# Pairing two supersteps per V tile: regrouped Q/K/V/out views, larger loads, four-way V transposes, and a rewritten issue plan

A Trainium2 kernel in Tile, reviewed for correctness before it was run.

## The reference

~~~python
import numpy as np
def setup_inputs():
    batch, heads, seq, dim = 8, 12, 512, 64
    return {
        "Q": np.random.randn(batch, heads, seq, dim).astype(np.float32),
        "K": np.random.randn(batch, heads, seq, dim).astype(np.float32),
        "V": np.random.randn(batch, heads, seq, dim).astype(np.float32),
    }
def reference(Q: np.ndarray, K: np.ndarray, V: np.ndarray) -> np.ndarray:
    Q_norm = Q / (np.linalg.norm(Q, axis=-2, keepdims=True) + 1e-10)
    K_norm = K / (np.linalg.norm(K, axis=-2, keepdims=True) + 1e-10)
    attn = np.einsum('bhnd,bhne->bhde', Q_norm, K_norm)
    attn = np.exp(attn - np.max(attn, axis=-1, keepdims=True))
    attn = attn / (np.sum(attn, axis=-1, keepdims=True) + 1e-10)
    return np.einsum('bhnd,bhde->bhne', V, attn).astype(np.float32)
import numpy as _np_drawn
_drawn = setup_inputs
def setup_inputs():
    _np_drawn.random.seed(176970710)
    return _drawn()
~~~

## The kernel before

This version passed the check below.

~~~python
from contextlib import ExitStack
import concourse.bass as bass
import concourse.tile as tile
from concourse import bass_utils, mybir
from concourse._compat import with_exitstack
from concourse.masks import make_identity
F32 = mybir.dt.float32
BF16 = mybir.dt.bfloat16
AF = mybir.ActivationFunctionType
ALU = mybir.AluOpType
D = 64
T = 16
HU = 4
J = T // 2
LN_EXP = 6
LO, HI = slice(0, D), slice(D, 2 * D)
class Order:
    HOP = 0.10
    SLACK = 0.05
    QUEUE = 8
    FLIGHT = 2.0
    CHUNK, FETCH, FIRST = 256, 6.1, 190
    def __init__(self, size):
        self.pieces = {}
        self.size = size
    def add(self, key, engines, after, behind, rank, emit):
        after, behind = (tuple(a for a in x if a is not None) for x in (after, behind))
        self.pieces[key] = (engines, after, behind, rank, emit)
    def pause(self, begin, cost, n, done):
        k0, k1 = (self.count - self.FIRST) // self.CHUNK, (self.count + n - self.FIRST) // self.CHUNK
        wait = 0.0
        if k1 > k0 and k1 >= 0:
            at = begin + cost * (self.FIRST + self.CHUNK * k1 - self.count) / n
            wait = max(0.0, self.last + self.FETCH - at)
            if done:
                self.last = at + wait
        if done:
            self.count += n
        return wait
    def run(self):
        end, begun, free, landed, order = {}, {}, {}, [], []
        self.count, self.last = 0, -9.0
        engines_of = {k: p[0] for k, p in self.pieces.items()}
        todo = dict(self.pieces)
        while todo:
            best = []
            for key, (engines, after, behind, rank, _) in todo.items():
                if any(a not in end for a in after + behind):
                    continue
                ready = max([end[a] + self.HOP for a in after] + [begun[a] for a in behind], default=0.7)
                pick = None
                for eng, cost in engines.items():
                    begin = max(ready, free.get(eng, 0.7))
                    if eng == "DMA":
                        if len(landed) >= self.QUEUE:
                            begin = max(begin, landed[-self.QUEUE])
                        done = max(begin + self.FLIGHT, landed[-1] if landed else 0.0) + cost
                        busy = begin + 0.45
                    else:
                        cost, bias = cost if isinstance(cost, tuple) else (cost, 0.0)
                        if eng == "PE":
                            cost += self.pause(begin, cost, self.size(key), False)
                        done = busy = begin + cost
                        done += bias
                    if pick is None or done < pick[0]:
                        pick = (done, begin, busy, eng, done if eng == "DMA" else busy)
                best.append((pick[1], rank, key, pick))
            first = min(b[0] for b in best)
            begin, rank, key, (_, _, busy, eng, done) = min(
                (b for b in best if b[0] <= first + self.SLACK), key=lambda b: (b[1], b[0], str(b[2])))
            end[key] = done
            begun[key] = begin
            free[eng] = busy
            if eng == "DMA":
                landed.append(done)
            if eng == "PE":
                cost = engines_of[key]["PE"]
                self.pause(begin, cost, self.size(key), True)
            order.append((begin, len(order), key, eng))
            del todo[key]
        self.end = end
        self.order = sorted(order)
        return [(self.pieces[key][4], eng) for _, _, key, eng in self.order]
@with_exitstack
def kernel_body(
    ctx: ExitStack,
    tc: tile.TileContext,
    Q: bass.AP,
    K: bass.AP,
    V: bass.AP,
    out: bass.AP,
):
    nc = tc.nc
    B, H, N, _ = Q.shape
    assert N == 32 * T and Q.shape[3] == D
    U = B * H // HU
    S = U // 2
    TAIL = S - 1
    WIDE = U - 1
    BOTH = S - 8
    Qu = Q.rearrange("b h (p t) d -> (b h p) (t d)", t=T)
    Ku = K.rearrange("b h (p t) d -> (b h p) (t d)", t=T)
    Vu = V.rearrange("b h (p t) d -> (b h p) (t d)", t=T)
    Qw = Q.rearrange("b h (p j) d -> (b h p j d)", j=J).rearrange("(u m p x) -> u p m x", m=2, p=128, x=J * D)
    Kw = K.rearrange("b h (p j) d -> (b h p j d)", j=J).rearrange("(u m p x) -> u p m x", m=2, p=128, x=J * D)
    Of = out.rearrange("b h n d -> (b h n d)").rearrange("(s r i p x) -> s i p r x", r=2, i=2, p=128, x=J * D)
    ctx.enter_context(tc.manual_schedule())
    NB = dict(qk=4, v=4, vb=4, qkb=2, vt=2, so=11, sm=2, ab=4)
    const = ctx.enter_context(tc.tile_pool(name="const", bufs=1))
    qp = ctx.enter_context(tc.tile_pool(name="qp", bufs=NB["qk"]))
    vp = ctx.enter_context(tc.tile_pool(name="vp", bufs=NB["v"]))
    vbp = ctx.enter_context(tc.tile_pool(name="vbp", bufs=NB["vb"]))
    qkp = ctx.enter_context(tc.tile_pool(name="qkp", bufs=NB["qkb"]))
    vtp = ctx.enter_context(tc.tile_pool(name="vtp", bufs=NB["vt"]))
    sop = ctx.enter_context(tc.tile_pool(name="sop", bufs=NB["so"]))
    small = ctx.enter_context(tc.tile_pool(name="small", bufs=NB["sm"]))
    ps_v = ctx.enter_context(tc.tile_pool(name="ps_v", bufs=1, space=bass.MemoryType.PSUM))
    ps_l = ctx.enter_context(tc.tile_pool(name="ps_l", bufs=1, space=bass.MemoryType.PSUM))
    ps_o = ctx.enter_context(tc.tile_pool(name="ps_o", bufs=2, space=bass.MemoryType.PSUM))
    grams_only = ExitStack()
    ps_g = grams_only.enter_context(tc.tile_pool(name="ps_g", bufs=1, space=bass.MemoryType.PSUM))
    late = {}
    def late_pool():
        if not late:
            grams_only.close()
            late["p"] = ctx.enter_context(tc.tile_pool(name="ps_t", bufs=4, space=bass.MemoryType.PSUM))
        return late["p"]
    qk32, v32, vb, qkb, gram, scr, kq, n2, r8, kqs, rq, lg, ex, ab, vps, vt, po, so = ({} for _ in range(18))
    def copy(eng, o, i):
        if eng == "ACT":
            nc.scalar.copy(o, i)
        elif eng == "DVE":
            nc.vector.tensor_copy(o, i)
        else:
            nc.gpsimd.tensor_scalar(out=o, in0=i, scalar1=1.0, scalar2=0.0, op0=ALU.mult, op1=ALU.add)
    def load_qk(u, x):
        if x == 0:
            qk32[u] = qp.tile([128, 2, T, D], F32, name="qk32")
        if u < WIDE:
            nc.sync.dma_start(out=qk32[u][:, x], in_=(Qu, Ku)[x][u * 128:(u + 1) * 128])
        else:
            nc.sync.dma_start(out=qk32[u][:, x].rearrange("p (m j) d -> p m (j d)", m=2), in_=(Qw, Kw)[x][u])
    def load_v(u):
        v32[u] = vp.tile([128, T, D], F32, name="v32")
        nc.sync.dma_start(out=v32[u], in_=Vu[u * 128:(u + 1) * 128])
    def store(s, i, k=None):
        rows = slice(None) if k is None else slice(k * (J // 2), (k + 1) * (J // 2))
        o = Of[s, i].rearrange("p r (j d) -> p r j d", d=D)
        nc.sync.dma_start(out=o[:, :, rows], in_=so[s, i][:, :, rows])
    def cast_qk(u, x):
        if x == 0:
            qkb[u] = qkp.tile([128, T, 2 * D], BF16, name="qkb")
        nc.vector.tensor_copy(qkb[u][:, :, x * D:(x + 1) * D], qk32[u][:, x])
    def cast_v(eng, u):
        s, r = divmod(u, 2)
        if r == 0:
            vb[s] = vbp.tile([128, T, 2, D], BF16, name="vb")
        copy(eng, vb[s][:, :, r], v32[u])
    def grams(u):
        s, r = divmod(u, 2)
        if r == 0:
            gram[s] = ps_g.tile([128, HU, 2, 2, 2 * D], F32, name="gram")
        for t in range(T if u < WIDE else J):
            for h in range(HU):
                if u < WIDE:
                    x = qkb[u][32 * h:32 * (h + 1), t, :]
                else:
                    x = qkb[u][64 * (h % 2):64 * (h % 2 + 1), J * (h // 2) + t, :]
                nc.tensor.matmul(gram[s][:, h, r, 0], x, x, start=(t == 0), stop=(t == (T if u < WIDE else J) - 1))
    def squares(s, n):
        if n == 0:
            scr[s] = small.tile([128, 2 * HU, D], F32, name="scr")
        half = (LO, HI)[n]
        nc.vector.scalar_tensor_tensor(
            out=scr[s][half], in0=gram[s][half, :, :, 0, half].rearrange("p h r d -> p (h r) d"), scalar=1e-20,
            in1=eye2[half, None, :].to_broadcast([D, 2 * HU, D]), op0=ALU.add, op1=ALU.mult,
        )
    def cross(eng, s):
        kq[s] = small.tile([128, 2 * HU, D], F32, name="kq")
        copy(eng, kq[s][HI], gram[s][HI, :, :, 0, LO].rearrange("p h r d -> p (h r) d"))
    def sums(s):
        n2[s] = small.tile([128, 2 * HU], F32, name="n2")
        nc.vector.tensor_reduce(out=n2[s], in_=scr[s], axis=mybir.AxisListType.X, op=ALU.add)
    def powers(s):
        ln = small.tile([128, 2 * HU], F32, name="ln")
        r8[s] = small.tile([128, 2 * HU], F32, name="r8")
        nc.scalar.activation(ln, n2[s], AF.Ln)
        nc.scalar.activation(r8[s], ln, AF.Exp, scale=-0.5)
    def scale_k(eng, s):
        kqs[s] = small.tile([128, 2 * HU, D], F32, name="kqs")
        (nc.vector if eng == "DVE" else nc.gpsimd).tensor_tensor(
            out=kqs[s][HI], in0=kq[s][HI], in1=r8[s][HI, :, None].to_broadcast([D, 2 * HU, D]), op=ALU.mult,
        )
    def scales_q(s):
        rq[s] = small.tile([128, HU], F32, name="rq")
        nc.scalar.copy(rq[s][LO], r8[s][LO, 0::2])
        nc.scalar.copy(rq[s][HI], r8[s][LO, 1::2])
    def logits(s):
        l = lg[s] = ps_l.tile([128, HU, D], F32, name="lg")
        for h in range(HU):
            nc.tensor.transpose(l[:, h, :], kqs[s][HI, 2 * h:2 * h + 2].rearrange("p r d -> p (r d)"), eye2[HI])
    def exps(s):
        e = small.tile([128, HU, D], F32, name="ex")
        z = small.tile([128, HU], F32, name="esum")
        for h in range(HU):
            nc.scalar.activation(e[:, h, :], lg[s][:, h, :], AF.Exp, scale=rq[s][:, h:h + 1], accum_out=z[:, h:h + 1])
        ex[s] = (e, z)
    def normalise(s):
        e, z = ex[s]
        ri = small.tile([128, HU], F32, name="rinv")
        nc.vector.reciprocal(ri, z)
        a = ab[s] = abs_[s % NB["ab"]]
        for half in (LO, HI):
            nc.vector.tensor_tensor(
                out=a[half, :, half], in0=e[half], in1=ri[half, :, None].to_broadcast([D, HU, D]), op=ALU.mult,
            )
    def vtrans(s, k, c):
        cs = range(2) if c is None else (c,)
        if c is None:
            ps = vps[s, k, c] = ps_v.tile([128, 2, J // 2, 128], BF16, name="vps")
        else:
            ps = vps[s, k, c] = late_pool().tile([128, 1, J // 2, 128], BF16, name="vps")
        for n, c in enumerate(cs):
            for j in range(J // 2):
                t = J * c + k * (J // 2) + j
                nc.tensor.transpose(ps[:, n, j, :], vb[s][:, t].rearrange("p r d -> p (r d)"), identb)
    def vcopy(eng, s, k, c):
        if k == 0 and not c:
            vt[s] = vtp.tile([128, J, 128, 2], BF16, name="vt")
        o = vt[s][:, k * (J // 2):(k + 1) * (J // 2)].rearrange("p j x c -> p c j x")
        copy(eng, o if c is None else o[:, c:c + 1], vps[s, k, c])
    def outs(s, x):
        i, k = divmod(x, 2)
        po[s, x] = ps_o.tile([128, J // 2, 2, D], F32, name="po")
        for j in range(J // 2):
            for e in range(2):
                h = 2 * i + e
                w = vt[s][:, k * (J // 2) + j, 32 * h:32 * (h + 1), :].rearrange("p x c -> p (x c)")
                nc.tensor.matmul(po[s, x][e * D:(e + 1) * D, j].rearrange("p r d -> p (r d)"), w, ab[s][:, h, :])
    def ocopy(eng, s, x):
        i, k = divmod(x, 2)
        if k == 0:
            so[s, i] = sop.tile([128, 2, J, D], F32, name="so")
        o = so[s, i][:, :, k * (J // 2):(k + 1) * (J // 2)].rearrange("p r j d -> p j r d")
        copy(eng, o, po[s, x])
    nc.scalar.add_instruction(mybir.InstLoadActFuncSet(
        name=nc.get_next_instruction_name(), engine=mybir.EngineType.Activation, ins=[], outs=[], act_func_set_id=LN_EXP))
    ident = const.tile([128, 128], F32, name="ident")
    make_identity(nc, ident)
    identb = const.tile([128, 128], BF16, name="identb")
    nc.gpsimd.tensor_copy(identb, ident)
    eye2 = const.tile([128, D], F32, name="eye2")
    nc.gpsimd.tensor_tensor(out=eye2, in0=ident[:, :D], in1=ident[:, D:], op=ALU.add)
    abs_ = []
    for i in range(NB["ab"]):
        a = const.tile([128, HU, 2 * D], BF16, name=f"ab{i}")
        nc.vector.memset(a, 0.0)
        abs_.append(a)
    def size(key):
        if key[0] == "gr" and key[1] >= WIDE:
            return 64
        return 8 if key[0] == "vt" and key[-1] is not None else {"gr": 128, "lg": 8, "vt": 16, "ou": 16}[key[0]]
    plan = Order(size)
    X = 1.29
    R = dict(cq=4, gr=3.211, sq=1.1, kq=1.1, rd=5.393, pw=2.74, sc=3, rq=1, lg=1.5, ex=1.5, nm=1.394, cv=5, vt=1.1, vc=4.693, ou=1.326, oc=0.6)
    BIAS = dict(sc=-0.3, kq=-0.6, cv=-0.3, vc=1, oc=5)
    QK_PACE, V_FROM, V_PACE, ST_LAG = 0.5249, 0.1777, 1.0559, 0.6059
    def vt_end(s):
        return ("vt", s, 1, 1 if s >= TAIL else None) if s >= 0 else None
    def v_at(v):
        return V_FROM + V_PACE * v / U
    def piece(key, engines, after, behind, rank, fn, *args):
        if key[0] in ("cv", "vc", "oc", "kq", "sc"):
            plan.add(key, engines, after, behind, rank, lambda eng: fn(eng, *args))
        else:
            plan.add(key, engines, after, behind, rank, lambda eng: fn(*args))
    def back(kind, i, n, *rest):
        return (kind, i - n, *rest) if i - n >= 0 else None
    for u in range(U):
        s, r = divmod(u, 2)
        at = QK_PACE * u / U
        free = [back("cq", u, NB["qk"], 0), back("cq", u, NB["qk"], 1)]
        piece(("lq", u), {"DMA": X}, free, [back("lk", u, 1)], at, load_qk, u, 0)
        piece(("lk", u), {"DMA": X}, free, [("lq", u)], at, load_qk, u, 1)
        piece(("cq", u, 0), {"DVE": 0.72}, [("lq", u), back("gr", u, NB["qkb"])], [back("cq", u, 1, 1)], R["cq"] + 0.01 * u, cast_qk, u, 0)
        piece(("cq", u, 1), {"DVE": 0.72}, [("lk", u)], [("cq", u, 0)], R["cq"] + 0.01 * u, cast_qk, u, 1)
        piece(("gr", u), {"PE": 1.6}, [("cq", u, 0), ("cq", u, 1), back("kq", s, 1)], [back("gr", u, 1)], R["gr"] + 0.01 * u, grams, u)
    for s in range(S):
        SM = NB["sm"]
        piece(("sq", s, 0), {"DVE": 0.70}, [("gr", 2 * s), ("gr", 2 * s + 1), back("rd", s, SM)], [], R["sq"] + 0.01 * s, squares, s, 0)
        piece(("sq", s, 1), {"DVE": 0.70}, [("gr", 2 * s), ("gr", 2 * s + 1)], [("sq", s, 0)], R["sq"] + 0.01 * s, squares, s, 1)
        piece(("kq", s), {"ACT": 0.60, "DVE": (0.70, BIAS["kq"])}, [("sq", s, 0), ("sq", s, 1), back("sc", s, SM)], [], R["kq"] + 0.01 * s, cross, s)
        piece(("rd", s), {"DVE": 0.69}, [("sq", s, 0), ("sq", s, 1), back("pw", s, SM)], [], R["rd"] + 0.01 * s, sums, s)
        piece(("pw", s), {"ACT": 0.5}, [("rd", s), back("rq", s, SM), back("sc", s, SM)], [], R["pw"] + 0.01 * s, powers, s)
        piece(("sc", s), {"POOL": (1.04, BIAS["sc"]), "DVE": 1.2}, [("pw", s), ("kq", s), back("lg", s, SM)], [], R["sc"] + 0.01 * s, scale_k, s)
        piece(("rq", s), {"ACT": 0.45}, [("pw", s), back("ex", s, SM)], [], R["rq"] + 0.01 * s, scales_q, s)
        piece(("lg", s), {"PE": 0.6}, [("sc", s), back("ex", s, 1)], [], R["lg"] + 0.01 * s, logits, s)
        piece(("ex", s), {"ACT": 1.30}, [("lg", s), ("rq", s), back("nm", s, NB["sm"])], [], R["ex"] + 0.01 * s, exps, s)
        piece(("nm", s), {"DVE": 1.12}, [("ex", s)] + [back("ou", s, NB["ab"], x) for x in range(4)], [], R["nm"] + 0.01 * s, normalise, s)
    for v in range(U):
        s = v // 2
        piece(("lv", v), {"DMA": X}, [back("cv", v, NB["v"])], [back("lv", v, 1)], v_at(v), load_v, v)
        piece(("cv", v), {"POOL": 1.15, "DVE": (0.72, BIAS["cv"])} if s >= BOTH else {"POOL": 1.15},
              [("lv", v), vt_end(v // 2 - NB["vb"])], [back("cv", v, 1)], R["cv"] + 0.01 * v, cast_v, v)
    for s in range(S):
        t = s >= TAIL
        halves = [(k, c) for k in range(2) for c in ((0, 1) if t else (None,))]
        for n, (k, c) in enumerate(halves):
            if not t:
                wait = [("vc", s, 0, None) if k else back("vc", s, 1, 1, None)]
            else:
                wait = [("vc", s - 1, k, c) if s > TAIL else ("kq", S - 1)]
            order = [("vt", s, *halves[n - 1]) if n else ("vt", s - 1, 1, 1 if s > TAIL else None) if s else None]
            piece(("vt", s, k, c), {"PE": 0.6 if t else 0.8}, [("cv", 2 * s), ("cv", 2 * s + 1)] + wait, order, R["vt"] + 0.01 * s, vtrans, s, k, c)
            order = [("vc", s, *halves[n - 1])] if n else []
            copies = {"ACT": 0.74 if t else 1.31}
            if s >= BOTH:
                copies["DVE"] = (0.74 if t else 1.42, BIAS["vc"])
            piece(("vc", s, k, c), copies, [("vt", s, k, c)] + [back("ou", s, NB["vt"], x) for x in range(4)], order, R["vc"] + 0.01 * s, vcopy, s, k, c)
        for x in range(4):
            i, k = divmod(x, 2)
            n = 4 * s + x - 2
            wait = [("oc", n // 4, n % 4)] if n >= 0 else []
            order = [("ou", s, x - 1) if x else back("ou", s, 1, 3)]
            piece(("ou", s, x), {"PE": 0.5}, [("vc", s, *h) for h in halves if h[0] == k] + [("nm", s)] + wait, order, R["ou"] + 0.01 * s, outs, s, x)
            n = 2 * s + i - NB["so"]
            free = [("st", n // 2, n % 2)] if k == 0 and n >= 0 else []
            order = [("oc", s, x - 1) if x else back("oc", s, 1, 3)]
            piece(("oc", s, x), {"ACT": 0.6, "DVE": (0.68, BIAS["oc"])} if s >= BOTH else {"ACT": 0.6}, [("ou", s, x)] + free, order, R["oc"] + 0.01 * s, ocopy, s, x)
        for i in range(2):
            order = [("st", s, 0) if i else back("st", s, 1, 1)]
            if (s, i) == (S - 1, 1):
                piece(("sh", s, i), {"DMA": 0.67}, [("oc", s, 2)], order, v_at(2 * s + i) + ST_LAG, store, s, i, 0)
                piece(("st", s, i), {"DMA": 0.67}, [("oc", s, 3)], [("sh", s, i)], v_at(2 * s + i) + ST_LAG, store, s, i, 1)
            else:
                piece(("st", s, i), {"DMA": X}, [("oc", s, 2 * i), ("oc", s, 2 * i + 1)], order, v_at(2 * s + i) + ST_LAG, store, s, i)
    for emit, eng in plan.run():
        emit(eng)
_INS = ['Q', 'K', 'V']
_OUTS = [((8, 12, 512, 64), 'float32')]
def kernel(**inputs):
    import numpy as _np
    import concourse.bacc as _bacc
    import concourse.tile as _tile
    from concourse import mybir as _mybir
    from concourse.bass_utils import run_bass_kernel_spmd as _run
    nc = _bacc.Bacc("TRN2", target_bir_lowering=False, num_devices=1)
    arrays, args = {}, []
    for name in _INS:
        a = _np.ascontiguousarray(inputs[name])
        if a.dtype.kind in "iu":
            a = a.astype(_np.int64)
        arrays[f"in_{name}_dram"] = a
        args.append(nc.dram_tensor(f"in_{name}_dram", a.shape, _mybir.dt.from_np(a.dtype), kind="ExternalInput").ap())
    for i, (shape, dtype) in enumerate(_OUTS):
        dt = _mybir.dt.from_np(_np.dtype(dtype))
        args.append(nc.dram_tensor(f"out_{i}_dram", shape, dt, kind="ExternalOutput").ap())
    with _tile.TileContext(nc) as tc:
        kernel_body(tc, *args)
    r = _run(nc, [arrays], core_ids=[0])
    got = tuple(r.results[0][f"out_{i}_dram"] for i in range(len(_OUTS)))
    return got[0]
~~~

## The change

The change makes the transfers larger. One DMA now brings both units of a superstep for Q or K, and V is loaded eight heads at a time with 8 KiB per partition, 32 sequence rows to a partition. The V transposes and copies are reorganised per pair of supersteps `w`, interleaving four row groups so that each head still yields 64 contiguous weight columns. The head groups are permuted alike in the Q, K, V and output views. The plan's keys, slot dependencies and tuned ranks follow the new tiles, with split loads at the start and end and a short tail using the PSUM banks freed by the grams.

~~~diff
--- before.py
+++ after.py
@@ -94,19 +94,22 @@
     B, H, N, _ = Q.shape
     assert N == 32 * T and Q.shape[3] == D
     U = B * H // HU
     S = U // 2
-    TAIL = S - 1
+    W = S // 2
+    TAIL = 3
     WIDE = U - 1
-    BOTH = S - 8
-    Qu = Q.rearrange("b h (p t) d -> (b h p) (t d)", t=T)
-    Ku = K.rearrange("b h (p t) d -> (b h p) (t d)", t=T)
-    Vu = V.rearrange("b h (p t) d -> (b h p) (t d)", t=T)
+    ONE = 2
+    BOTH = S - 2
+    Qu = Q.rearrange("b h (p t) d -> (b h p) (t d)", t=T).rearrange("(w r e p) x -> w e p r x", r=2, e=2, p=128)
+    Ku = K.rearrange("b h (p t) d -> (b h p) (t d)", t=T).rearrange("(w r e p) x -> w e p r x", r=2, e=2, p=128)
+    Vu = V.rearrange("b h (p t) d -> (b h p) (t d)", t=2 * T).rearrange("(w r p) x -> w r p x", r=2, p=128)
     Qw = Q.rearrange("b h (p j) d -> (b h p j d)", j=J).rearrange("(u m p x) -> u p m x", m=2, p=128, x=J * D)
     Kw = K.rearrange("b h (p j) d -> (b h p j d)", j=J).rearrange("(u m p x) -> u p m x", m=2, p=128, x=J * D)
-    Of = out.rearrange("b h n d -> (b h n d)").rearrange("(s r i p x) -> s i p r x", r=2, i=2, p=128, x=J * D)
+    Of = out.rearrange("b h n d -> (b h n d)").rearrange(
+        "(w r e i p x) -> w e i p r x", r=2, e=2, i=2, p=128, x=J * D)
     ctx.enter_context(tc.manual_schedule())
-    NB = dict(qk=4, v=4, vb=4, qkb=2, vt=2, so=11, sm=2, ab=4)
+    NB = dict(qk=3, v=3, vb=2, qkb=2, vt=2, so=12, sm=2, ab=4)
     const = ctx.enter_context(tc.tile_pool(name="const", bufs=1))
     qp = ctx.enter_context(tc.tile_pool(name="qp", bufs=NB["qk"]))
     vp = ctx.enter_context(tc.tile_pool(name="vp", bufs=NB["v"]))
     vbp = ctx.enter_context(tc.tile_pool(name="vbp", bufs=NB["vb"]))
@@ -132,31 +135,39 @@
         elif eng == "DVE":
             nc.vector.tensor_copy(o, i)
         else:
             nc.gpsimd.tensor_scalar(out=o, in0=i, scalar1=1.0, scalar2=0.0, op0=ALU.mult, op1=ALU.add)
-    def load_qk(u, x):
-        if x == 0:
-            qk32[u] = qp.tile([128, 2, T, D], F32, name="qk32")
-        if u < WIDE:
-            nc.sync.dma_start(out=qk32[u][:, x], in_=(Qu, Ku)[x][u * 128:(u + 1) * 128])
+    def load_qk(s, x, r):
+        w, e = divmod(s, 2)
+        if s not in qk32:
+            qk32[s] = qp.tile([128, 2, 2, T, D], F32, name="qk32")
+        if 2 * s + (r or 0) >= WIDE:
+            nc.sync.dma_start(out=qk32[s][:, x, r].rearrange("p (m j) d -> p m (j d)", m=2), in_=(Qw, Kw)[x][U - 1])
+        elif r is None:
+            nc.sync.dma_start(out=qk32[s][:, x].rearrange("p r t d -> p r (t d)"), in_=(Qu, Ku)[x][w, e])
         else:
-            nc.sync.dma_start(out=qk32[u][:, x].rearrange("p (m j) d -> p m (j d)", m=2), in_=(Qw, Kw)[x][u])
-    def load_v(u):
-        v32[u] = vp.tile([128, T, D], F32, name="v32")
-        nc.sync.dma_start(out=v32[u], in_=Vu[u * 128:(u + 1) * 128])
+            nc.sync.dma_start(out=qk32[s][:, x, r].rearrange("p t d -> p (t d)"), in_=(Qu, Ku)[x][w, e, :, r])
+    def load_v(w, r, c):
+        if (w, r) not in v32:
+            v32[w, r] = vp.tile([128, 2, T * D], F32, name="v32")
+        o, i = v32[w, r], Vu[w, r].rearrange("p (c x) -> p c x", c=2)
+        if c is None:
+            nc.sync.dma_start(out=o.rearrange("p c x -> p (c x)"), in_=Vu[w, r])
+        else:
+            nc.sync.dma_start(out=o[:, c], in_=i[:, c])
     def store(s, i, k=None):
         rows = slice(None) if k is None else slice(k * (J // 2), (k + 1) * (J // 2))
-        o = Of[s, i].rearrange("p r (j d) -> p r j d", d=D)
+        o = Of[s // 2, s % 2, i].rearrange("p r (j d) -> p r j d", d=D)
         nc.sync.dma_start(out=o[:, :, rows], in_=so[s, i][:, :, rows])
     def cast_qk(u, x):
+        s, r = divmod(u, 2)
         if x == 0:
             qkb[u] = qkp.tile([128, T, 2 * D], BF16, name="qkb")
-        nc.vector.tensor_copy(qkb[u][:, :, x * D:(x + 1) * D], qk32[u][:, x])
-    def cast_v(eng, u):
-        s, r = divmod(u, 2)
-        if r == 0:
-            vb[s] = vbp.tile([128, T, 2, D], BF16, name="vb")
-        copy(eng, vb[s][:, :, r], v32[u])
+        nc.vector.tensor_copy(qkb[u][:, :, x * D:(x + 1) * D], qk32[s][:, x, r])
+    def cast_v(eng, w, r, c):
+        if w not in vb:
+            vb[w] = vbp.tile([128, 2 * T, 2, D], BF16, name="vb")
+        copy(eng, vb[w][:, c * T:(c + 1) * T, r], v32[w, r][:, c].rearrange("p (t d) -> p t d", d=D))
     def grams(u):
         s, r = divmod(u, 2)
         if r == 0:
             gram[s] = ps_g.tile([128, HU, 2, 2, 2 * D], F32, name="gram")
@@ -213,31 +224,30 @@
         for half in (LO, HI):
             nc.vector.tensor_tensor(
                 out=a[half, :, half], in0=e[half], in1=ri[half, :, None].to_broadcast([D, HU, D]), op=ALU.mult,
             )
-    def vtrans(s, k, c):
-        cs = range(2) if c is None else (c,)
-        if c is None:
-            ps = vps[s, k, c] = ps_v.tile([128, 2, J // 2, 128], BF16, name="vps")
-        else:
-            ps = vps[s, k, c] = late_pool().tile([128, 1, J // 2, 128], BF16, name="vps")
-        for n, c in enumerate(cs):
-            for j in range(J // 2):
-                t = J * c + k * (J // 2) + j
-                nc.tensor.transpose(ps[:, n, j, :], vb[s][:, t].rearrange("p r d -> p (r d)"), identb)
-    def vcopy(eng, s, k, c):
-        if k == 0 and not c:
-            vt[s] = vtp.tile([128, J, 128, 2], BF16, name="vt")
-        o = vt[s][:, k * (J // 2):(k + 1) * (J // 2)].rearrange("p j x c -> p c j x")
-        copy(eng, o if c is None else o[:, c:c + 1], vps[s, k, c])
+    def vtrans(w, q, f):
+        js = range(2 * q, 2 * q + 2) if f is None else (2 * q + f,)
+        pool = ps_v if f is None else late_pool()
+        ps = vps[w, q, f] = pool.tile([128, 4, len(js), 128], BF16, name="vps")
+        for n, j in enumerate(js):
+            for c in range(4):
+                nc.tensor.transpose(ps[:, c, n, :], vb[w][:, J * c + j].rearrange("p r d -> p (r d)"), identb)
+    def vcopy(eng, w, q, f):
+        if w not in vt:
+            vt[w] = vtp.tile([128, J, 128, 4], BF16, name="vt")
+        o = vt[w][:, 2 * q:2 * q + 2] if f is None else vt[w][:, 2 * q + f:2 * q + f + 1]
+        copy(eng, o, vps[w, q, f].rearrange("p c j x -> p j x c"))
     def outs(s, x):
         i, k = divmod(x, 2)
+        w, half = divmod(s, 2)
         po[s, x] = ps_o.tile([128, J // 2, 2, D], F32, name="po")
         for j in range(J // 2):
             for e in range(2):
                 h = 2 * i + e
-                w = vt[s][:, k * (J // 2) + j, 32 * h:32 * (h + 1), :].rearrange("p x c -> p (x c)")
-                nc.tensor.matmul(po[s, x][e * D:(e + 1) * D, j].rearrange("p r d -> p (r d)"), w, ab[s][:, h, :])
+                x16 = slice(16 * (4 * half + h), 16 * (4 * half + h + 1))
+                v = vt[w][:, k * (J // 2) + j, x16, :].rearrange("p x c -> p (x c)")
+                nc.tensor.matmul(po[s, x][e * D:(e + 1) * D, j].rearrange("p r d -> p (r d)"), v, ab[s][:, h, :])
     def ocopy(eng, s, x):
         i, k = divmod(x, 2)
         if k == 0:
             so[s, i] = sop.tile([128, 2, J, D], F32, name="so")
@@ -261,13 +271,11 @@
             return 64
         return 8 if key[0] == "vt" and key[-1] is not None else {"gr": 128, "lg": 8, "vt": 16, "ou": 16}[key[0]]
     plan = Order(size)
     X = 1.29
-    R = dict(cq=4, gr=3.211, sq=1.1, kq=1.1, rd=5.393, pw=2.74, sc=3, rq=1, lg=1.5, ex=1.5, nm=1.394, cv=5, vt=1.1, vc=4.693, ou=1.326, oc=0.6)
-    BIAS = dict(sc=-0.3, kq=-0.6, cv=-0.3, vc=1, oc=5)
-    QK_PACE, V_FROM, V_PACE, ST_LAG = 0.5249, 0.1777, 1.0559, 0.6059
-    def vt_end(s):
-        return ("vt", s, 1, 1 if s >= TAIL else None) if s >= 0 else None
+    R = dict(cq=0.9, gr=4.521, sq=0.9, kq=0.9, rd=3, pw=1.253, sc=0.6, rq=5, lg=0.611, ex=1.1, nm=1.1, cv=3.926, vt=2.078, vc=0.6, ou=2.92, oc=0.6)
+    BIAS = dict(sc=-0.6, kq=-0.6, cv=2, vc=-0.6, oc=0.3)
+    QK_PACE, V_FROM, V_PACE, ST_LAG = 0.7483, 0.01, 0.9977, 0.8243
     def v_at(v):
         return V_FROM + V_PACE * v / U
     def piece(key, engines, after, behind, rank, fn, *args):
         if key[0] in ("cv", "vc", "oc", "kq", "sc"):
@@ -275,16 +283,25 @@
         else:
             plan.add(key, engines, after, behind, rank, lambda eng: fn(*args))
     def back(kind, i, n, *rest):
         return (kind, i - n, *rest) if i - n >= 0 else None
+    def parts(s):
+        return (0, 1) if s < ONE or s == S - 1 else (None,)
+    def loaded(x, s, r):
+        return ("l" + "qk"[x], s, r if len(parts(s)) == 2 else None)
+    last = None
+    for s in range(S):
+        free = [back("cq", 2 * s + r, 2 * NB["qk"], x) for r in range(2) for x in range(2)]
+        for r in parts(s):
+            at = QK_PACE * (2 * s + (r or 0)) / U
+            for x in range(2):
+                key = loaded(x, s, r)
+                piece(key, {"DMA": X if r is not None else 2 * X}, free, [last], at, load_qk, s, x, r)
+                last = key
     for u in range(U):
         s, r = divmod(u, 2)
-        at = QK_PACE * u / U
-        free = [back("cq", u, NB["qk"], 0), back("cq", u, NB["qk"], 1)]
-        piece(("lq", u), {"DMA": X}, free, [back("lk", u, 1)], at, load_qk, u, 0)
-        piece(("lk", u), {"DMA": X}, free, [("lq", u)], at, load_qk, u, 1)
-        piece(("cq", u, 0), {"DVE": 0.72}, [("lq", u), back("gr", u, NB["qkb"])], [back("cq", u, 1, 1)], R["cq"] + 0.01 * u, cast_qk, u, 0)
-        piece(("cq", u, 1), {"DVE": 0.72}, [("lk", u)], [("cq", u, 0)], R["cq"] + 0.01 * u, cast_qk, u, 1)
+        piece(("cq", u, 0), {"DVE": 0.72}, [loaded(0, s, r), back("gr", u, NB["qkb"])], [back("cq", u, 1, 1)], R["cq"] + 0.01 * u, cast_qk, u, 0)
+        piece(("cq", u, 1), {"DVE": 0.72}, [loaded(1, s, r)], [("cq", u, 0)], R["cq"] + 0.01 * u, cast_qk, u, 1)
         piece(("gr", u), {"PE": 1.6}, [("cq", u, 0), ("cq", u, 1), back("kq", s, 1)], [back("gr", u, 1)], R["gr"] + 0.01 * u, grams, u)
     for s in range(S):
         SM = NB["sm"]
         piece(("sq", s, 0), {"DVE": 0.70}, [("gr", 2 * s), ("gr", 2 * s + 1), back("rd", s, SM)], [], R["sq"] + 0.01 * s, squares, s, 0)
@@ -296,34 +313,45 @@
         piece(("rq", s), {"ACT": 0.45}, [("pw", s), back("ex", s, SM)], [], R["rq"] + 0.01 * s, scales_q, s)
         piece(("lg", s), {"PE": 0.6}, [("sc", s), back("ex", s, 1)], [], R["lg"] + 0.01 * s, logits, s)
         piece(("ex", s), {"ACT": 1.30}, [("lg", s), ("rq", s), back("nm", s, NB["sm"])], [], R["ex"] + 0.01 * s, exps, s)
         piece(("nm", s), {"DVE": 1.12}, [("ex", s)] + [back("ou", s, NB["ab"], x) for x in range(4)], [], R["nm"] + 0.01 * s, normalise, s)
-    for v in range(U):
-        s = v // 2
-        piece(("lv", v), {"DMA": X}, [back("cv", v, NB["v"])], [back("lv", v, 1)], v_at(v), load_v, v)
-        piece(("cv", v), {"POOL": 1.15, "DVE": (0.72, BIAS["cv"])} if s >= BOTH else {"POOL": 1.15},
-              [("lv", v), vt_end(v // 2 - NB["vb"])], [back("cv", v, 1)], R["cv"] + 0.01 * v, cast_v, v)
+    def turns(w):
+        return [(q, f) for q in range(4) for f in ((0, 1) if w == W - 1 and q >= TAIL else (None,))]
+    last, turned = None, None
+    for w in range(W):
+        both = 2 * w >= BOTH
+        for r in range(2):
+            halves = (0, 1) if (w, r) == (W - 1, 1) else (None,)
+            n = 2 * w + r - NB["v"]
+            for c in halves:
+                free = [("cv", n // 2, n % 2, h) for h in range(2)] if n >= 0 else []
+                piece(("lv", w, r, c), {"DMA": X if c is not None else 2 * X}, free, [last], v_at(4 * w + 2 * r + (c or 0)), load_v, w, r, c)
+                last = ("lv", w, r, c)
+            for c in range(2):
+                free = [("vt", w - NB["vb"], *t) for t in turns(w - NB["vb"])] if w >= NB["vb"] else []
+                piece(("cv", w, r, c), {"POOL": 1.15, "DVE": (0.72, BIAS["cv"])} if both else {"POOL": 1.15},
+                      [("lv", w, r, c if len(halves) == 2 else None)] + free, [("cv", w, r, 0)] if c else [], R["cv"] + 0.01 * (4 * w + 2 * r + c), cast_v, w, r, c)
+        for n, (q, f) in enumerate(turns(w)):
+            if f is None:
+                before = turns(w)[n - 1] if n else turns(w - 1)[-1] if w else None
+                wait = [("vc", w if n else w - 1, *before)] if before else []
+            else:
+                wait = [("kq", S - 1)] + ([("vc", w, *turns(w)[n - 4])] if n >= 4 and turns(w)[n - 4][1] is not None else [])
+            piece(("vt", w, q, f), {"PE": 0.6 if f is not None else 0.8}, [("cv", w, r, c) for r in range(2) for c in range(2)] + wait, [turned],
+                  R["vt"] + 0.02 * w, vtrans, w, q, f)
+            turned = ("vt", w, q, f)
+            copies = {"ACT": 0.74 if f is not None else 1.31}
+            if both:
+                copies["DVE"] = (0.74 if f is not None else 1.42, BIAS["vc"])
+            free = [("ou", 2 * (w - NB["vt"]) + e, x) for e in range(2) for x in range(4)] if w >= NB["vt"] else []
+            piece(("vc", w, q, f), copies, [("vt", w, q, f)] + free, [("vc", w, *turns(w)[n - 1])] if n else [], R["vc"] + 0.02 * w, vcopy, w, q, f)
     for s in range(S):
-        t = s >= TAIL
-        halves = [(k, c) for k in range(2) for c in ((0, 1) if t else (None,))]
-        for n, (k, c) in enumerate(halves):
-            if not t:
-                wait = [("vc", s, 0, None) if k else back("vc", s, 1, 1, None)]
-            else:
-                wait = [("vc", s - 1, k, c) if s > TAIL else ("kq", S - 1)]
-            order = [("vt", s, *halves[n - 1]) if n else ("vt", s - 1, 1, 1 if s > TAIL else None) if s else None]
-            piece(("vt", s, k, c), {"PE": 0.6 if t else 0.8}, [("cv", 2 * s), ("cv", 2 * s + 1)] + wait, order, R["vt"] + 0.01 * s, vtrans, s, k, c)
-            order = [("vc", s, *halves[n - 1])] if n else []
-            copies = {"ACT": 0.74 if t else 1.31}
-            if s >= BOTH:
-                copies["DVE"] = (0.74 if t else 1.42, BIAS["vc"])
-            piece(("vc", s, k, c), copies, [("vt", s, k, c)] + [back("ou", s, NB["vt"], x) for x in range(4)], order, R["vc"] + 0.01 * s, vcopy, s, k, c)
         for x in range(4):
             i, k = divmod(x, 2)
             n = 4 * s + x - 2
             wait = [("oc", n // 4, n % 4)] if n >= 0 else []
             order = [("ou", s, x - 1) if x else back("ou", s, 1, 3)]
-            piece(("ou", s, x), {"PE": 0.5}, [("vc", s, *h) for h in halves if h[0] == k] + [("nm", s)] + wait, order, R["ou"] + 0.01 * s, outs, s, x)
+            piece(("ou", s, x), {"PE": 0.5}, [("vc", s // 2, *t) for t in turns(s // 2) if t[0] // 2 == k] + [("nm", s)] + wait, order, R["ou"] + 0.01 * s, outs, s, x)
             n = 2 * s + i - NB["so"]
             free = [("st", n // 2, n % 2)] if k == 0 and n >= 0 else []
             order = [("oc", s, x - 1) if x else back("oc", s, 1, 3)]
             piece(("oc", s, x), {"ACT": 0.6, "DVE": (0.68, BIAS["oc"])} if s >= BOTH else {"ACT": 0.6}, [("ou", s, x)] + free, order, R["oc"] + 0.01 * s, ocopy, s, x)
~~~

## The check

The check is the build for the chip, then a run in the instruction-level simulator with its race detector on. The run must end, and the outputs must be finite and agree with the reference within bounds. The ways it can end:

A. it passes
B. a data race: two accesses to the same memory (SBUF, PSUM or DRAM) that nothing orders, a PSUM bank conflict among them
C. a semaphore race: a wait that different increments can meet, or an increment or clear that is not ordered with a wait and can change what the wait sees
D. deadlock or hang: instructions wait on each other for ever, whether the build finds the cycle, the simulator stops, or the run times out
E. NaN or inf turns up in an output or on the way
F. wrong values: finite, but they differ from the reference by more than the check allows
G. a read of memory that was never written or still holds another tile's data, or an access out of bounds
H. the build refuses the kernel: no space, an operand or instruction that the hardware rules do not allow, or a check of the builder such as low-precision accumulation
I. the chip stops the program with an error

## The review, before the run

**Index mapping (largest risk).** U=24, S=12, W=6.
- `Qu`/`Ku` use `(w r e p) x -> w e p r x`, so unit (s=2w+e, r) is head group 4w+2r+e.
- `Vu` has 1536 rows of 2048. Row p of `Vu[w, r]` is head 8(2w+r)+p//16, so half 0/1 is group 4w+2r+half. `outs` takes `w, half = divmod(s, 2)`, which agrees.
- `Of` uses `(w r e i p x)`, the same group.
- The wide unit is s=11, r=1, group 20+2+1=23. `Qw[U - 1]` is that group, and `parts(11)` is split, so r=1 takes the wide branch and r=0 does not.

**Row order.** V partition x of a head holds rows 32x+t with t=8c+j. `vtrans` reads `vb[w][:, J * c + j]`, at most index 31. `vcopy` stores (j, x, c), so weight column m=4x+c stands for row 32x+8c+j = 8m+j. The output wants partition 64e+m, row j: they match. The slice `x16` ends at 128, and 16×4 gives 64 contiguous columns. The (r d) partitions meet the block-diagonal `ab[s]` with the same r.

**Shapes.** `qk32[s][:, x]` flattens to [128,2,1024], as does `Qu[w, e]`. The cast is [128,16,64] on both sides. `vcopy` is [128,2,128,4] on both sides, or [128,1,128,4] in the tail.

**Space.** SBUF per partition is about 48 (qk) + 24 (v) + 16 (vb) + 8 (qkb) + 16 (vt) + 48 (so) + 14 (small) + 5 (const) = 179 KiB. The Trainium skill's "SBUF — State Buffer" page gives about 208 KiB usable. PSUM is vps 1, lg 1, po 2, gram 4: eight banks. The new vps is 4·2·128 bf16 = 2 KiB, exactly one bank; the tail tile is 1 KiB.

**Slot reuse against the plan.** Tile supplies the semaphores, so the plan must only emit each slot's old users before its new first write.
- qk (3): the loads wait on `back("cq", 2 * s + r, 2 * NB["qk"], x)`, all four casts of s-3.
- v (3): `lv` waits on both casts of tile n-3.
- vb (2): every `cv` waits on all turns of `vt` w-2.
- vt (2): every `vc` waits on eight `ou` pieces of w-2.
- so (12): n = 2s+i-12, waiting on `st`.
- ps_v (1): each normal turn waits on the previous turn's `vc`, across w too.
- po (2), gram, small and ab keep their old rules.

**Tail.** `turns(5)` is (0,None),(1,None),(2,None),(3,0),(3,1). Only the last two call `late_pool()`, and both wait on `("kq", S - 1)`. That key follows both `sq` pieces and all grams, so the gram pool closes after its last reader. Two tiles in four slots need no reuse.

**Plan completeness.** Every referenced key exists: `loaded` yields None or r just as `parts` does, `lv(5,1,·)` is split for both producer and consumer, and `ou` selects turns with `t[0] // 2 == k`. A missing key would leave `best` empty and stop the build. Dependencies run from w to w-1 or w-2, or from s to s-1 through s-4, or for `so` to s-6, with no cycle. `end` holds `busy` for engines, so the negative biases affect only the engine choice; sorting by begin stays topological.

**Uninitialised reads.** `vt` turns wait on all four casts, covering 32×2 slabs of `vb`. Each `ou` waits on the turns that write its four j rows.

**PSUM and numerics.** Each transpose writes an aligned 256-byte run and each `outs` matmul is complete in itself, so no accumulation group spans others. bf16 rounding is as before.

**Least trusted.** `vps[w, q, f].rearrange(...)` and `o.rearrange("p c x -> p (c x)")` act on a bare tile, where the earlier code always sliced first. If tiles lacked that method the build would stop. Bare tiles are already passed as operands and sliced like access patterns, so this probably works. After that comes the unordered `cv` sequence across r and w, which the load order and ranks keep monotone.

Chances: A 88%, B 2%, C 1%, D 2%, E 1%, F 2%, G 1%, H 3%, I 0%.

Forecast: A

## The result

The version passed the check. It also gave the right result on a Trainium2 chip.

## Why

**Head groups.** The three input views and the output view must name the same heads. For superstep s = 2w+e and unit r, `"(w r e p) x -> w e p r x"` picks head group 4w+2r+e for Q and K. `Of`, with `"(w r e i p x)"`, writes that group. V is read eight heads at a time: `Vu[w, r]` holds groups 4w+2r and 4w+2r+1, sixteen partitions to a head. `outs` picks between them with `w, half = divmod(s, 2)`, so `half` equals e. The wide unit is s = 11, r = 1, which is group 20+2+1 = 23, and the load reads `(Qw, Kw)[x][U - 1]`. Swapping r and e in the Q, K or output view alone would combine or store data of different heads and give finite wrong numbers (not run).

**Row order.** Slab t = 8c+j on V partition x of a head is sequence row 32x+8c+j. `vcopy` rearranges `"p c j x -> p j x c"`, so weight column 4x+c stands for row 8(4x+c)+j. `Of` wants row 8m+j on partition 64e'+m, with e' the head within the pair. The two agree. Storing c before x within each head's 64 columns would put column 16c+x there, and rows would be permuted within each head.

**SBUF slots.** Each new first write comes after the old tile's users in the plan:
- A Q/K load waits on `back("cq", 2 * s + r, 2 * NB["qk"], x)` for both r and both x: the four casts of superstep s-3, with three slots.
- A V load of tile 2w+r waits on both casts of tile 2w+r-3, with three slots.
- A `cv` waits on every turn of `vt` for w-2, with two `vb` slots. So in the plan at most two `vb` tiles are live at once.
- A `vc` waits on all eight `ou` pieces of w-2, with two `vt` slots.

Loads, casts and outputs are now counted in three units: u, s and w. The factor of two in `2 * NB["qk"]` and the range over `e` in the `ou` list are where a slip was easiest. Leaving `e` out would have let `vt` be rewritten in the plan while the odd superstep still had to read it (not run).

**PSUM.** The normal `vps` tile is 4·2·128 bf16 values, 2 KiB, exactly one bank. `ps_v` has one slot, and each normal turn waits on the `vc` of the turn before, including the last turn of w-1. With `lg`, two `po` and four gram banks, all eight are taken. In the last w only turns (3,0) and (3,1) call `late_pool()`. Both wait on `("kq", S - 1)`, which follows both `sq` pieces of s = 11, which follow the last grams. The gram pool is therefore closed after its last reader has been emitted. The two late tiles use two of four slots, so they need no reuse rule.

**Transposes.** Each one writes 128 adjacent bf16 values, an even run starting on a 4-byte boundary. The Trainium skill's "PSUM — Partial Sum Buffer" page says that in this form every element lands at its own address. It also says that such a transpose clears the bank's bits, which is harmless because no accumulation is open in that bank.

**Build.** `rearrange` on whole tiles, as in `vps[w, q, f].rearrange(...)`, was accepted, since the version built and ran.

**Not settled.** No run leaves out any one wait, so it is not shown which waits are necessary and which Tile would have supplied by itself. The order the plan produced, the error margin and the effect on speed are not shown.

## On a chip

A simulator pass alone may leave open how the chip's PSUM treats the two-byte transposes, which by the Trainium skill's PSUM page write in pairs of slots; the code keeps every run even and aligned. Here that gap is narrowed, because the result states that this version also gave the right answer on a Trainium2 chip. Nothing shown tells how many chip runs there were or how timing varied between them.

## The review in hindsight

The forecast was right. The deciding steps were the two index traces: the group number 4w+2r+e carried through Q, K, V and `Of`, and "weight column m=4x+c stands for row 32x+8c+j = 8m+j". Together with the slot list and the tail's wait on `("kq", S - 1)`, they cover the main places where regrouping could have gone wrong.

One step was weaker than it needed to be. The review left "the unordered `cv` sequence across r and w" as a doubt and leaned on "the load order and ranks" to keep it monotone. Ranks are only preferences. The after-list bounds the number of live tiles without them: `free = [("vt", w - NB["vb"], *t) for t in turns(w - NB["vb"])]` admits at most two live `vb` tiles, and there are two slots. The casts of one `vb` tile also write disjoint slabs, so their order among themselves does not matter. That list does not by itself put the first cast of w before the first cast of w+1; for that the load order and ranks are still what the review had.

The doubt about `rearrange` on a bare tile was fairly placed as a build question, and the build answered it.

## What to carry to other kernels

When loads are regrouped, write each view's index as one formula from loop variables to head and row, and check that all of them give the same head, and that views whose rows are contracted or matched with each other (here Q with K, and V with the output) give the same row. When tiles change size, redo every reuse distance in the unit of the new tile, and list all readers of the old one, including those of both halves. When PSUM banks pass from one pool to another late in a kernel, find the dependency that puts the first new write after the last old read. Rest such arguments on stated dependencies, not on tuned priorities.
